# A change to a kernel

A Trainium2 kernel in Tile. Each change is traced through the code before it is run; then its result is given, and at the end why.

## The inputs

From the reference program:

~~~python
D_MODEL = 1024
BATCH = 1
SEQ = 256
DEPTH = 2
GRID_W = 64
CTX_LEN = 256
HEAD_DIM = 64
A_HEADS = 6
A_KV_HEADS = 2
WINDOW = 128
B_HEADS = 4
NA_ROWS = 8
NA_COLS = 16
C_HEADS = 6
C_KV_HEADS = 2
MIX_WIDTH = (A_HEADS + B_HEADS + C_HEADS) * HEAD_DIM
Q_BLOCK = 128
ROPE_BASE = 10000.0
N_EXPERTS = 16
N_EXPERT_GROUPS = 4
TOP_K = 2
D_EXPERT = 512
EXPERT_BLOCK = 512
N_MOD = 6
LN_EPS = 1e-6
QK_EPS = 1e-6
NEG_INF = -1e30
DEEPNORM_ALPHA = (2 * DEPTH) ** 0.25
DEEPNORM_BETA = (8 * DEPTH) ** -0.25
PROJ_SIZES = (A_HEADS * HEAD_DIM, A_KV_HEADS * HEAD_DIM, A_KV_HEADS * HEAD_DIM,
              B_HEADS * HEAD_DIM, B_HEADS * HEAD_DIM, B_HEADS * HEAD_DIM,
              C_HEADS * HEAD_DIM, C_KV_HEADS * HEAD_DIM, C_KV_HEADS * HEAD_DIM)
PROJ_WIDTH = sum(PROJ_SIZES)
VALUE_SLOTS = (2, 5, 8)
kernel_name = 'hybrid_dit_parallel_heads_grouped_moe'
_drawn_inputs = setup_inputs
def setup_inputs(seed: int = 0) -> dict:
    key = jax.random.key(seed)
    ks = jax.random.split(key, 21)
    nrm = jax.random.normal
    f32 = jnp.float32
    col_scale = np.concatenate([np.full((s,), DEEPNORM_BETA if i in VALUE_SLOTS else 1.0, np.float32)
                                for i, s in enumerate(PROJ_SIZES)])
    return {
        'x': nrm(ks[0], (BATCH, SEQ, D_MODEL), f32),
        'c': nrm(ks[1], (BATCH, D_MODEL), f32),
        'ctx': nrm(ks[2], (BATCH, CTX_LEN, D_MODEL), f32),
        'c_ctx': nrm(ks[3], (D_MODEL,), f32),
        'w_in': nrm(ks[4], (DEPTH, D_MODEL, PROJ_WIDTH), f32) * (D_MODEL ** -0.5) * jnp.asarray(col_scale),
        'w_out': nrm(ks[5], (DEPTH, MIX_WIDTH, D_MODEL), f32) * (MIX_WIDTH ** -0.5 * DEEPNORM_BETA),
        'sink': 0.5 * nrm(ks[6], (DEPTH, A_HEADS), f32),
        'rpb': 0.1 * nrm(ks[7], (DEPTH, B_HEADS, 2 * NA_ROWS - 1, 2 * NA_COLS - 1), f32),
        'q_gain': 1.0 + 0.05 * nrm(ks[8], (DEPTH, HEAD_DIM), f32),
        'k_gain': 1.0 + 0.05 * nrm(ks[9], (DEPTH, HEAD_DIM), f32),
        'w_ada': nrm(ks[10], (DEPTH, D_MODEL, N_MOD * D_MODEL), f32) * (0.1 * D_MODEL ** -0.5),
        'b_ada': 0.01 * nrm(ks[11], (DEPTH, N_MOD * D_MODEL), f32),
        'ln1_g': 1.0 + 0.05 * nrm(ks[12], (DEPTH, D_MODEL), f32),
        'ln1_b': 0.01 * nrm(ks[13], (DEPTH, D_MODEL), f32),
        'ln2_g': 1.0 + 0.05 * nrm(ks[14], (DEPTH, D_MODEL), f32),
        'ln2_b': 0.01 * nrm(ks[15], (DEPTH, D_MODEL), f32),
        'w_router': nrm(ks[16], (D_MODEL, N_EXPERTS), f32) * (D_MODEL ** -0.5),
        'router_bias': 0.01 * nrm(ks[17], (N_EXPERTS,), f32),
        'w1': nrm(ks[18], (DEPTH, N_EXPERTS, D_MODEL, D_EXPERT), f32) * (D_MODEL ** -0.5),
        'w3': nrm(ks[19], (DEPTH, N_EXPERTS, D_MODEL, D_EXPERT), f32) * (D_MODEL ** -0.5),
        'w2': nrm(ks[20], (DEPTH, N_EXPERTS, D_EXPERT, D_MODEL), f32) * (D_EXPERT ** -0.5 * DEEPNORM_BETA),
    }
def setup_inputs(seed=0):
    import zlib
    import numpy as np
    out = dict(_drawn_inputs(seed))
    spreads = {}
    factors = {'sink': 38.277, 'rpb': 22.873, 'q_gain': 8.0, 'k_gain': 5.395}
    for name, (base, spread) in spreads.items():
        noise = np.random.default_rng([zlib.crc32(name.encode()), seed]).standard_normal(out[name].shape)
        drawn = base * np.exp(spread * noise) if base else spread * noise
        out[name] = jnp.asarray(drawn.astype(out[name].dtype))
    for name, factor in factors.items():
        out[name] = (out[name] * factor).astype(out[name].dtype)
    return out
~~~

## The kernel

This version passes the check below. Parts that the changes do not touch are left out, as marked.

~~~python
from contextlib import ExitStack
import numpy as np
import concourse.bass as bass
import concourse.tile as tile
from concourse import mybir
from concourse._compat import with_exitstack
F32 = mybir.dt.float32
F32R = mybir.dt.float32r
BF16 = mybir.dt.bfloat16
I32 = mybir.dt.int32
U32 = mybir.dt.uint32
AF = mybir.ActivationFunctionType
ALU = mybir.AluOpType
AX = mybir.AxisListType
PSUM = bass.MemoryType.PSUM
DRAM = bass.MemoryType.DRAM
P = 128
D = 1024
KT = 8
L = 2
NT_LAT = 2
GRID_W = 64
N_TOK = 512
HD = 64
NE = 16
DE = 512
CAP = (112, 64)
ALPHA = float((2 * L) ** 0.25)
EPS = 1e-6
# ... lines 30 to 38 stand in the diff
for _n, _w in (("ident", 128), ("bmask", 64), ("cosx", 128), ("sinx", 128), ("iota", 128), ("ebase0", 16), ("ebase1", 16), ("obase0", 16), ("obase1", 16),
               ("ig", 4), ("ie", 16), ("aux", 4), ("tri", 128), ("maskA", 256), ("ones", 128)):
    if _n == "tri":
        N_KEEP = _off
    CONSTS[_n] = (_off, _w)
# ... lines 44 to 79 left out
def layers(ctx: ExitStack, tc: tile.TileContext, x_in, x_ctx, c_in, w_in, w_out, w_ada, rows_in, lnv, sink, gains, rpbp,
           w_router, rbias, w1, w3, w2, consts, ln2c, out, dbg=None):
    nc = tc.nc
    V, S, G, T = nc.vector, nc.scalar, nc.gpsimd, nc.tensor
    def dump(name, ap):
        if dbg is not None and name in dbg:
            nc.sync.dma_start(dbg[name], ap)
    cpool = ctx.enter_context(tc.tile_pool(name="const", bufs=1))
    xpool = ctx.enter_context(tc.tile_pool(name="xs", bufs=1))
    ring = ctx.enter_context(tc.tile_pool(name="ring", bufs=RING_A))
    wsp = ctx.enter_context(tc.tile_pool(name="wsp", bufs=3))
    sm = ctx.enter_context(tc.tile_pool(name="sm", bufs=6))
# ... lines 92 to 101 left out
    cosx = cc("cosx").rearrange("p (t d) -> p t d", t=2)
    sinx = cc("sinx").rearrange("p (t d) -> p t d", t=2)
    cbf = cpool.tile([P, P + N_CONST - N_KEEP], BF16, name="cbf")
    G.tensor_copy(cbf[:, :P], ident)
    with tc.tile_pool(name="ctmp", bufs=1) as ctmp:
# ... lines 107 to 128 left out
    V.memset(epsc, EPS)
    csil = cpool.tile([P, KT, 32], F32, name="csil")
    V.memset(csil, 0.0)
    S.activation(out=csil[:, :, 0:2], in_=cT, func=AF.Silu)
    lncol = cpool.tile([P, 2, KT], F32, name="lncol")
    G.dma_start(lncol, ln2c)
    def unit(src, pool=ring, tag="w"):
        t = pool.tile([P, 2048], F32, tag=tag, name="w")
        nc.sync.dma_start(t, src)
        return t
    def split_w(w, n=1024):
        h = wsp.tile([P, n], F32R, tag="wh", name="wh")
        lo = wsp.tile([P, n], F32R, tag="wl", name="wl")
        S.copy(h, w)
        V.tensor_tensor(out=lo, in0=w, in1=h.bitcast(F32), op=ALU.subtract)
        return h, lo
    def mm3(out_, ah, al, bh, bl, start, stop):
        T.matmul(out_, ah, bh, start=start, stop=False)
# ... lines 147 to 163 stand in the diff
    def norm(r, dst):
        st = sm.tile([P, 2, 6], F32, tag="bnst", name="st")
        for j in range(2):
            V.bn_stats(out=st[:, j], in_=r[:, j * 512:(j + 1) * 512])
        mv = sm.tile([P, 2], F32, tag="bnmv", name="mv")
        V.bn_aggr(out=mv, in_=st)
        sd = sm.tile([P, 1], F32, tag="sd", name="sd")
        S.activation(out=sd, in_=mv[:, 1:2], func=AF.Sqrt, bias=epsc)
        ve = sm.tile([P, 1], F32, tag="ve", name="ve")
        V.tensor_scalar(out=ve, in0=mv[:, 1:2], scalar1=EPS, scalar2=None, op0=ALU.add)
        y = sm.tile([P, 1], F32, tag="ny", name="y")
        V.reciprocal(y, sd)
        a = sm.tile([P, 1], F32, tag="na", name="a")
        V.scalar_tensor_tensor(out=a, in0=y, scalar=y, in1=ve, op0=ALU.mult, op1=ALU.mult)
        V.tensor_scalar(out=a, in0=a, scalar1=-0.5, scalar2=1.5, op0=ALU.mult, op1=ALU.add)
        V.tensor_tensor(out=y, in0=y, in1=a, op=ALU.mult)
        V.tensor_scalar(out=dst, in0=r, scalar1=mv[:, 0:1], scalar2=y, op0=ALU.subtract, op1=ALU.mult)
    def bcast(bcp, src_row):
        t = bcp.tile([P, D], F32, tag="bc", name="bc")
# ... lines 183 to 185 left out
    def spread_bias(lh):
        S.dma_start(toep[lh].rearrange("q r k -> r q k"),
# ... lines 188 to 193 left out
    ucol = [[cpool.tile([P, 2, KT], F32, name=f"ucol{l}{v}") for v in range(2)] for l in range(L)]
    def row_vec(l, v):
        t = adar.tile([P, 256], F32, tag="vec", name="vec")
        G.dma_start(t, rows_in[l, v].rearrange("(g c) -> g c", g=4).unsqueeze(1).broadcast_to([4, 32, 256]))
        return t
    def ada(l, v, ps, tag):
        base = row_vec(l, v)
# ... lines 201 to 207 stand in the diff
                             w[:, k * 1024 + g * 256:k * 1024 + g * 256 + 256], start=(k == 0), stop=(k == 1))
            if u == 0 and v in (1, 2, 4, 5):
                V.scalar_tensor_tensor(out=row, in0=acc[:, 0:256], scalar=1.0, in1=base, op0=ALU.add,
# ... lines 211 to 218 stand in the diff
                          acc[:, 0:256].rearrange("p (j g c) -> p g j c", j=2, g=4)[:, :, :, 0:2])
        elif v == 2:
            G.dma_start(modd[l][0], row)
        elif v == 3:
            keep["sh2"] = row
        elif v == 4:
            g2 = adar.tile([P, 256], F32, tag="row2", name="g2")
            V.tensor_tensor(out=g2, in0=row, in1=row_vec(l, 6), op=ALU.mult)
            G.dma_start(modd[l][1], g2)
            b2 = adar.tile([P, 256], F32, tag="row2", name="b2")
            V.tensor_tensor(out=b2, in0=row, in1=row_vec(l, 7), op=ALU.mult)
            V.tensor_tensor(out=b2, in0=b2, in1=keep["sh2"], op=ALU.add)
            G.dma_start(modd[l][2], b2)
        else:
            G.dma_start(modd[l][3], row)
# ... lines 234 to 247 stand in the diff
        n_q = n_out * P
# ... lines 249 to 255 stand in the diff
                wk = sa.enter_context(tc.tile_pool(name="wk", bufs=2, side="right"))
                att = xs if not last else xs[:, 2:4]
                heads = {"A": 6, "B": 4, "C": 6}
                col0 = {"A": 0, "B": 384, "C": 640}
                banks = {f"{g}{b}": (g, b, 0, heads[g]) for g in "ABC" for b in range(2)}
                if not last:
                    for g in "AC":
                        banks[g + "2"], banks[g + "3"] = (g, 2, 0, 4), (g, 2, 4, 6)
                    banks["B2"] = ("B", 2, 0, 4)
                pend = []
                bias = [None]
                nev = [0]
                def evac(out_, in_):
                    nev[0] += 1
                    if nev[0] % 2:
                        S.copy(out_, in_)
                    else:
                        V.tensor_copy(out_, in_)
                class Bank:
                    def __init__(self, key):
                        self.grp, self.b, self.h0, self.h1 = banks[key]
                        self.nb = 1 if self.b < 2 else 2
                        self.nh = self.h1 - self.h0
                        self.o = None
                        self.nm = sm.tile([P, self.nb, self.nh], F32, tag="nm", name="nm", bufs=3)
                        self.z = sm.tile([P, self.nb, self.nh], F32, tag="z", name="z", bufs=3)
                def scores(ps, bk, h):
                    grp, b, nb = bk.grp, bk.b, bk.nb
                    qk, nq = qkt[grp], heads[grp]
                    kv = h if grp == "B" else h % 2
                    kh, kl = nq + kv, nq + (8 - nq) + kv // 2
                    r = slice(64 * (kv % 2), 64 * (kv % 2) + 64)
                    s = ps.tile([P, 512], F32, tag="s", name="s")
                    i = h - bk.h0
                    for c in range(nb):
                        q = slice((b + c) * P, (b + c + 1) * P)
                        k = slice(0, 512) if nb == 1 else slice(256, 512)
                        so = s if nb == 1 else s[:, c * 256:(c + 1) * 256]
                        T.matmul(so, qk[:, h, q], qk[:, kh, k], start=True, stop=False)
                        T.matmul(so, qk[r, h, q], qk[r, kl, k], start=False, stop=nb == 2 or grp != "A")
                    if nb == 1 and grp == "A":
                        o = 128 * (1 - b)
                        T.matmul(s[:, o:o + 128], identb, maskb[:, b], start=False, stop=True)
                    if nb == 1 and grp == "B":
                        V.tensor_tensor(out=s[:, 0:256], in0=s[:, 0:256], in1=bias[0][:, b, h], op=ALU.add)
                    mx = sm.tile([P, 2], F32, tag="mx", name="mx")
                    V.reduce_max(out=mx[:, :nb], in_=s.rearrange("p (b k) -> p b k", b=nb), axis=AX.X)
                    scale = HD ** -0.5
                    nm = bk.nm[:, :, i]
                    if grp == "A":
                        V.tensor_scalar(out=nm, in0=mx[:, :nb], scalar1=-scale, scalar2=nsink[:, l * 6 + h:l * 6 + h + 1],
                                        op0=ALU.mult, op1=ALU.min)
                    else:
                        V.tensor_scalar(out=nm, in0=mx[:, :nb], scalar1=-scale, scalar2=None, op0=ALU.mult)
                    p_ = wk.tile([P, 512], F32, tag="p", name="p", bufs=3)
                    w = 512 // nb
                    for c in range(nb):
                        S.activation(out=p_[:, c * w:(c + 1) * w], in_=s[:, c * w:(c + 1) * w], func=AF.Exp,
                                     scale=scale, bias=bk.nm[:, c, i:i + 1], accum_out=bk.z[:, c, i:i + 1])
                    return p_
                def values(ps, po, bk, h, p_):
# ... lines 317 to 319 left out
                    if bk.o is None:
                        bk.o = po.tile([P, 512], F32, tag="o", name="o")
                    tp = ps.tile([P, 512], F32, tag="s", name="ptp")
# ... lines 323 to 327 left out
                    for c in range(nb):
                        oc = (c * nh + i) * HD
                        for k in range(nk):
                            T.matmul(bk.o[:, oc:oc + HD], pt[:, (c * nk + k) * P:(c * nk + k + 1) * P],
                                     vt[:, (2 * (nb - 1)) + k, v0:v0 + HD], start=(k == 0), stop=(k == nk - 1))
                    if h < bk.h1 - 1:
                        return
                    if bk.grp == "A":
                        es = sm.tile([P, nb, nh], F32, tag="es", name="es", bufs=2)
                        V.tensor_tensor(out=es, in0=bk.nm, in1=sinkb[:, l * 6 + bk.h0:l * 6 + bk.h1][:, None, :].to_broadcast(
                            [P, nb, nh]), op=ALU.add)
                        S.activation(out=es, in_=es, func=AF.Exp)
                        V.tensor_tensor(out=bk.z, in0=bk.z, in1=es, op=ALU.add)
                    rz = sm.tile([P, nb, nh], F32, tag="rz", name="rz", bufs=2)
                    V.reciprocal(rz, bk.z)
                    c0 = col0[bk.grp] + bk.h0 * HD
                    V.tensor_tensor(
                        out=att[:, bk.b:bk.b + nb, c0:c0 + nh * HD].rearrange("p c (h d) -> p c h d", d=HD),
                        in0=bk.o[:, :nb * nh * HD].rearrange("p (c h d) -> p c h d", c=nb, d=HD),
                        in1=rz.unsqueeze(3).to_broadcast([P, nb, nh, HD]), op=ALU.mult)
# ... lines 348 to 360 stand in the diff
                    ctab = sp.enter_context(tc.tile_pool(name="ctab", bufs=1, side="right")).tile(
                        [P, 2, 4, HD], F32, name="ctab")
                    wp = sp.enter_context(tc.tile_pool(name="wp", bufs=2, side="right"))
                    pp = sp.enter_context(tc.tile_pool(name="pp", bufs=4, space=PSUM))
# ... lines 365 to 372 stand in the diff
                        for t in range(2):
                            for i, tab in enumerate((cosx, sinx)):
                                G.tensor_tensor(out=ctab[:, t, 2 * qk + i], in0=tab[:, t],
                                                in1=gainb[:, l, 2 * qk + i], op=ALU.mult)
                    for r in range(2):
                        for k2 in range(4):
                            tp = ps.tile([P, 512], F32, tag="s", name="xtp")
                            for k in range(2):
                                for t in range(2):
                                    kt = 2 * k2 + k
                                    T.transpose(tp[:, (2 * k + t) * P:(2 * k + t + 1) * P],
                                                xs[:, 2 * r + t, kt * P:(kt + 1) * P], ident)
                            uf = wp.tile([P, 512], F32, tag="wa", name="uf")
                            for k in range(2):
                                kt = 2 * k2 + k
                                a = slice(k * 256, (k + 1) * 256)
                                sc, sh = ucol[l][0][:, r, kt:kt + 1], ucol[l][1][:, r, kt:kt + 1]
                                if k == 0:
                                    S.activation(out=uf[:, a], in_=tp[:, a], func=AF.Identity, scale=sc, bias=sh)
                                else:
                                    V.tensor_scalar(out=uf[:, a], in0=tp[:, a], scalar1=sc, scalar2=sh, op0=ALU.mult,
                                                    op1=ALU.add)
                            ufv = uf.rearrange("p (k c) -> p k c", k=2)
                            hh = uth[:, 2 * k2:2 * k2 + 2, r * 256:(r + 1) * 256]
                            S.copy(hh, ufv)
                            V.tensor_tensor(out=utl[:, 2 * k2:2 * k2 + 2, r * 256:(r + 1) * 256], in0=ufv,
                                            in1=hh.bitcast(F32), op=ALU.subtract)
                    dump(f"uth{l}", uth.bitcast(F32))
                    def rope(src, t, h0, h1, ca, sn):
                        n = h1 - h0
                        sh = src[:, h0 * HD:h1 * HD]
                        t1 = wp.tile([P, 512], F32, tag="wa", name="t1")
                        t2 = wp.tile([P, 512], F32, tag="wb", name="t2")
                        V.tensor_tensor(out=t1[:, :n * HD].rearrange("p (h d) -> p h d", d=HD),
                                        in0=sh.rearrange("p (h d) -> p h d", d=HD),
                                        in1=ca[:, None, :].to_broadcast([P, n, HD]), op=ALU.mult)
                        V.tensor_tensor(out=t2[:, :n * HD].rearrange("p (h s d) -> p h s d", s=2, d=32),
                                        in0=sh.rearrange("p (h s d) -> p h s d", s=2, d=32)[:, :, ::-1, :],
                                        in1=sn.rearrange("p (s d) -> p s d", s=2)[:, None].to_broadcast([P, n, 2, 32]),
# ... lines 412 to 453 stand in the diff
                            sv = src[:, :kc].rearrange("p (i x d) -> p i x d", x=2, d=HD)
                            qv = hl[:, :2 * kc].rearrange("p (i x d) -> p i x d", x=4, d=HD)
                            hh = qv[:, :, 0::3]
                            S.copy(hh, sv)
                            V.tensor_tensor(out=qv[:, :, 1:3], in0=sv, in1=hh.bitcast(F32), op=ALU.subtract)
                        kd = 2 * kc + nk * 2 * HD
                        sv = src[:, kc:512].rearrange("p (h d) -> p h d", d=HD)
                        hh = hl[:, 2 * kc:kd].rearrange("p (h x d) -> p h x d", x=2, d=HD)
                        S.copy(hh, sv.unsqueeze(2).to_broadcast([P, nk, 2, HD]))
                        V.tensor_tensor(out=hl[:, kd:kd + nk * HD].rearrange("p (h d) -> p h d", d=HD), in0=sv,
                                        in1=hh[:, :, 0].bitcast(F32), op=ALU.subtract)
                        a = 0 if lo == 0 else nq
                        n = 8 + nk // 2
                        while a < n:
                            m = min(4, n - a)
                            tp = ps.tile([P, 512], F32R, tag="s", name="qtp")
                            for i in range(m):
                                T.transpose(tp[:, i * P:(i + 1) * P], hl[:, (a + i) * P:(a + i + 1) * P], identr)
# ... lines 472 to 522 stand in the diff
                    ps = sp.enter_context(tc.tile_pool(name="ps_b", bufs=6, space=PSUM))
                    po = sp.enter_context(tc.tile_pool(name="po_b", bufs=2, space=PSUM))
                    oth = upool.tile([P, KT, n_q], F32R, tag="uth", name="oth")
                    otl = upool.tile([P, KT, n_q], F32R, tag="utl", name="otl")
                    bt = wk2.tile([P, 2, 4, 256], F32, name="bias")
                    for b in range(2):
                        for r2 in range(2):
                            r = 2 * b + r2
                            nc.sync.dma_start(
                                bt[64 * r2:64 * r2 + 64, b],
                                toep[l * 4:l * 4 + 4, :, 3 - r:7 - r].rearrange("h q r k -> q h (r k)"))
                    bv = bt.rearrange("p b h (k c) -> p (b h k) c", c=64)
# ... lines 535 to 546 stand in the diff
                            for k in range(4):
                                T.transpose(tp[:, k * P:(k + 1) * P], att[:, t, (a + k) * P:(a + k + 1) * P], ident)
                            tv = tp.rearrange("p (k c) -> p k c", c=P)
                            oh = oth[:, a:a + 4, t * P:(t + 1) * P]
                            S.copy(oh, tv)
                            V.tensor_tensor(out=otl[:, a:a + 4, t * P:(t + 1) * P], in0=tv, in1=oh.bitcast(F32),
                                            op=ALU.subtract)
                        if not last:
                            S.dma_start(xs[:, t], (x_in if t < 2 else x_ctx)[:, t % 2])
                    if l > 0:
                        lg, lb = [wk2.tile([P, D], F32, name=f"lnb{i}") for i in range(2)]
                        for i, tl in enumerate((lg, lb)):
                            G.dma_start(tl.rearrange("p (g c) -> p g c", g=4), ln_row(l - 1, 2 + i))
                        for t in range(n_out):
                            G.tensor_tensor(out=xs[:, t], in0=xs[:, t], in1=lg, op=ALU.mult)
                            G.tensor_tensor(out=xs[:, t], in0=xs[:, t], in1=lb, op=ALU.add)
            ringb = sb.enter_context(tc.tile_pool(name="ringb", bufs=RING_B, side="right"))
            bcp = st.enter_context(tc.tile_pool(name="bc", bufs=5))
            tmp = st.enter_context(tc.tile_pool(name="tmp", bufs=2))
            units = [unit(w_out[l, u]) for u in range(4)]
            u2d = dpool.tile([n_out * P, D], F32, name=f"u2d{l}")
            aff = sm.tile([P, n_out, NE], F32, tag="aff", bufs=1, name="aff")
            with ExitStack() as sp:
                pp = sp.enter_context(tc.tile_pool(name="po", bufs=5, space=PSUM))
                pt2 = sp.enter_context(tc.tile_pool(name="po2", bufs=2, space=PSUM))
                pr_ = sp.enter_context(tc.tile_pool(name="po3", bufs=1, space=PSUM))
                for grp in ([(0,), (1,)] if last else [(0, 1), (2, 3)]):
                    acc = {(t, n): pp.tile([P, 512], F32, tag="acc", name="oacc") for t in grp for n in range(2)}
                    for kt in range(KT):
                        wh, wl = split_w(units[kt // 2][:, (kt % 2) * 1024:(kt % 2) * 1024 + 1024])
                        for t in grp:
                            for n in range(2):
                                mm3(acc[t, n], oth[:, kt, t * P:(t + 1) * P], otl[:, kt, t * P:(t + 1) * P],
                                    wh[:, n * 512:(n + 1) * 512], wl[:, n * 512:(n + 1) * 512],
                                    start=(kt == 0), stop=(kt == 7))
                    r = grp[0] // 2
                    if grp[0] % 2 == 0:
                        g1, gg, bb = bcast(bcp, mod_row(l, 0, r)), bcast(bcp, mod_row(l, 1, r)), bcast(bcp, mod_row(l, 2, r))
                        lg, lb = bcast(bcp, ln_row(l, 0)), bcast(bcp, ln_row(l, 1))
                    for t in grp:
                        z = tmp.tile([P, D], F32, tag="z", name="z")
                        for n in range(2):
                            V.tensor_tensor(out=z[:, n * 512:(n + 1) * 512], in0=acc[t, n],
                                            in1=g1[:, n * 512:(n + 1) * 512], op=ALU.mult)
                        V.scalar_tensor_tensor(out=z, in0=xs[:, t], scalar=ALPHA, in1=z, op0=ALU.mult, op1=ALU.add)
                        norm(z, z)
                        u2 = tmp.tile([P, D], F32, tag="u2", name="u2", bufs=1)
                        V.tensor_tensor(out=u2, in0=z, in1=gg, op=ALU.mult)
                        V.tensor_tensor(out=u2, in0=u2, in1=bb, op=ALU.add)
                        nc.sync.dma_start(u2d[t * P:(t + 1) * P], u2)
                        G.tensor_tensor(out=xs[:, t], in0=z, in1=lg, op=ALU.mult)
                        G.tensor_tensor(out=xs[:, t], in0=xs[:, t], in1=lb, op=ALU.add)
                        lgt = pr_.tile([P, 512], F32, tag="lgt", name="lgt")
                        for hf in range(2):
                            tp = pt2.tile([P, 512], F32, tag="tp", name="u2p")
                            for k in range(4):
                                kt = hf * 4 + k
                                T.transpose(tp[:, k * P:(k + 1) * P], u2[:, kt * P:(kt + 1) * P], ident)
                            ut = tmp.tile([P, 512], F32, tag="u2t", name="ut")
                            S.copy(ut, tp)
                            for k in range(4):
                                kt = hf * 4 + k
                                T.matmul(lgt[:, 0:NE], ut[:, k * P:(k + 1) * P], wr[:, kt], start=(kt == 0),
# ... lines 610 to 617 stand in the diff
    def route(l, aff, nt, mp, ps):
        cap = CAP[l]
        sh = [P, nt, NE]
        tt = lambda nm, shape=sh, dt=F32: mp.tile(shape, dt, name=nm)
        sel = tt("sel")
        gs, g2 = tt("gs", [P, nt, 8]), tt("g2", [P, nt, 4])
        G.memset(gs, 4 * NEG)
        V.tensor_tensor(out=sel, in0=aff, in1=rbb[:, None, :].to_broadcast(sh), op=ALU.add)
        s4 = sel.rearrange("p t (g e) -> p (t g) e", e=4)
        hi, lo = tt("hi", [P, nt * 4, 2]), tt("lo", [P, nt * 4, 2])
        V.tensor_tensor(out=hi, in0=s4[:, :, 0::2], in1=s4[:, :, 1::2], op=ALU.max)
        V.tensor_tensor(out=lo, in0=s4[:, :, 0::2], in1=s4[:, :, 1::2], op=ALU.min)
        g2f = g2.rearrange("p t g -> p (t g)")
        h1 = tt("h1", [P, nt * 4])
        V.tensor_tensor(out=h1, in0=hi[:, :, 0], in1=hi[:, :, 1], op=ALU.min)
        V.tensor_tensor(out=g2f, in0=lo[:, :, 0], in1=lo[:, :, 1], op=ALU.max)
        V.tensor_tensor(out=hi[:, :, 0], in0=hi[:, :, 0], in1=hi[:, :, 1], op=ALU.max)
        V.tensor_tensor(out=g2f, in0=g2f, in1=h1, op=ALU.max)
        V.tensor_tensor(out=gs[:, :, 0:4], in0=hi[:, :, 0].rearrange("p (t g) -> p t g", g=4), in1=g2, op=ALU.add)
# ... lines 637 to 647 left out
        V.tensor_tensor(out=off, in0=cc("ig")[:, None, :].to_broadcast([P, nt, 4]),
                        in1=gi[:, :, 0:1].to_broadcast([P, nt, 4]), op=ALU.not_equal)
        V.scalar_tensor_tensor(out=s4, in0=off.rearrange("p t g -> p (t g)").unsqueeze(2).to_broadcast([P, nt * 4, 4]),
                               scalar=NEG, in1=s4, op0=ALU.mult, op1=ALU.add)
# ... lines 652 to 659 left out
        V.tensor_tensor(out=ohb, in0=ohs[0], in1=ohs[1], op=ALU.add)
        pp = ps.tile([P, 512], F32, tag="ix", name="posp")
# ... lines 662 to 668 left out
        V.tensor_scalar(out=posm, in0=ohb, scalar1=-1.0, scalar2=4096.0, op0=ALU.add, op1=ALU.mult)
        V.tensor_tensor(out=posm, in0=posm, in1=pp[:, 0:nt * NE].rearrange("p (t e) -> p t e", e=NE), op=ALU.add)
# ... lines 671 to 703 left out
    class Experts:
# ... lines 705 to 723 left out
        def transposed(self, src, n, tag):
            kk, cap, m2 = n // P, self.cap, self.m2
            h = m2.tile([P, kk, P], F32R, tag=tag + "h", name="h")
            lo = m2.tile([P, kk, P], F32R, tag=tag + "l", name="lo")
            for a in range(0, kk, 4):
                tp = self.ps2.tile([P, 512], F32, tag="tp", name="tp")
# ... lines 730 to 736 left out
        def up(self, m, x, us):
# ... lines 738 to 740 left out
            for u in range(2):
                for q in range(2):
                    wh, wl = split_w(us[u][:, q * 1024:(q + 1) * 1024])
                    for k in range(2):
                        kt = u * 4 + q * 2 + k
# ... lines 746 to 755 left out
        def result(self, hs, us, dst):
            cap = self.cap
            hh, hlo = self.transposed(hs, DE, "g")
            acc = [self.ps1.tile([P, 512], F32, tag=f"y{n}", name="yacc") for n in range(2)]
            for k in range(4):
                wh, wl = split_w(us[k // 2][:, (k % 2) * 1024:(k % 2) * 1024 + 1024])
# ... lines 762 to 768 left out
    def moe(l, ringb, u2d, aff, nt, sb, ahead):
# ... lines 770 to 772 left out
        with ExitStack() as st:
            mp = st.enter_context(tc.tile_pool(name="moe", bufs=1))
            with ExitStack() as sp:
                m2 = sp.enter_context(tc.tile_pool(name="moe2", bufs=2))
                ps1 = sp.enter_context(tc.tile_pool(name="ps1", bufs=1, space=PSUM))
                ps2 = sp.enter_context(tc.tile_pool(name="ps2", bufs=2, space=PSUM))
# ... lines 779 to 813 left out
            with tc.If(over > cap):
                with ExitStack() as so:
                    m2 = so.enter_context(tc.tile_pool(name="over", bufs=1))
                    mo = so.enter_context(tc.tile_pool(name="over1", bufs=1))
                    ps1 = so.enter_context(tc.tile_pool(name="ops1", bufs=1, space=PSUM))
                    ps2 = so.enter_context(tc.tile_pool(name="ops2", bufs=2, space=PSUM))
                    ex = Experts(l, nt, u2d, m2, ps1, ps2, 1)
                    ydo = dpool.tile([NE, n_ov, D], F32, name=f"ydo{l}")
                    with tc.For_i(0, NE, 1) as e:
# ... lines 823 to 829 left out
                        pc = mo.tile([P, nt], F32, name="pc")
# ... lines 831 to 850 left out
            for t in range(nt):
                y0, y1 = ys[t]
                S.mul(y0, y0, gates[0][:, t:t + 1])
                V.scalar_tensor_tensor(out=y0, in0=y1, scalar=gates[1][:, t:t + 1], in1=y0, op0=ALU.mult, op1=ALU.add)
                V.tensor_tensor(out=y0, in0=y0, in1=bcs[t // 2], op=ALU.mult)
                V.scalar_tensor_tensor(out=y0, in0=xs[:, t], scalar=ALPHA, in1=y0, op0=ALU.mult, op1=ALU.add)
                if l < L - 1:
                    norm(y0, xs[:, t])
                else:
                    z = tmp.tile([P, D], F32, tag="z", name="z")
                    norm(y0, z)
                    V.tensor_tensor(out=z, in0=z, in1=bcs[-2], op=ALU.mult)
                    V.tensor_tensor(out=z, in0=z, in1=bcs[-1], op=ALU.add)
                    nc.sync.dma_start(out[t * P:(t + 1) * P], z)
            dump(f"x2_{l}", xs)
    for l in range(L):
        with ExitStack() as sb:
# ... lines 868 to 874 stand in the diff
    deint = np.concatenate([np.arange(0, HD, 2), np.arange(1, HD, 2)])
    swap = np.concatenate([np.arange(1, HD, 2), np.arange(0, HD, 2)])
    head = lambda base, h, perm: base + h * HD + perm
    plain = np.arange(HD)
# ... lines 879 to 901 left out
    vec = np.concatenate([f("b_ada").reshape(L, 6, D), f("ln1_g")[:, None], f("ln1_b")[:, None]], 1)
# ... lines 903 to 920 left out
def kernel(**inputs):
# ... lines 922 to 926 left out
    for name in ORDER:
        a = np.ascontiguousarray(arr[name])
        feeds[f"in_{name}_dram"] = a
        args.append(nc.dram_tensor(f"in_{name}_dram", a.shape, mybir.dt.from_np(a.dtype), kind="ExternalInput").ap())
    args.append(nc.dram_tensor("out_0_dram", (256, D), F32, kind="ExternalOutput").ap())
# ... lines 932 to 935 left out
~~~

## The check

Each version is built for the chip and then run in the instruction-level simulator with its race detector on. The run must end, and the outputs must be finite and agree with the reference within bounds. A version can fail by a data race, a semaphore race, a deadlock, NaN or inf, wrong values, a read of memory that it has not written, or a refusal by the build. The simulator fills memory that was never written with NaN and refuses most reads of bytes that still belong to an earlier tile. Tile gives a tile its slot at its first write; tiles of one tag take their slots in the order in which the code first writes them, while other ready work may be reordered; a deadlock over slots is found when the kernel is built.

## Change 1, to the kernel above

~~~diff
--- before.py
+++ after.py
@@ -30,9 +30,9 @@
 NEG = -1e30
 RPB_W = 127
 BIG_TOK = 16384.0
-RING_A = 4
+RING_A = 3
 ADA_EARLY = 4
-RING_B = 6
+RING_B = 7
 A_ORDER = (0, 3, 1, 4, 2, 5)
 CONSTS = {}
 _off = 0
@@ -147,17 +147,17 @@
         T.matmul(out_, ah, bl, start=False, stop=False)
         T.matmul(out_, al, bh, start=False, stop=stop)
     def rsqrt(v, n):
-        yi = sm.tile([P, n], I32, tag="rs_i", name="yi")
+        yi = sm.tile([P, n], I32, tag="rs_i", bufs=2, name="yi")
         V.tensor_scalar(out=yi, in0=v.bitcast(I32), scalar1=1, scalar2=None, op0=ALU.logical_shift_right)
-        y = sm.tile([P, n], F32, tag="rs_y", name="y")
+        y = sm.tile([P, n], F32, tag="rs_y", bufs=2, name="y")
         V.tensor_scalar(out=y.bitcast(I32), in0=yi, scalar1=-1.0, scalar2=float(0x5F3759DF), op0=ALU.mult,
                         op1=ALU.add)
         for _ in range(3):
-            a = sm.tile([P, n], F32, tag="rs_a", name="a")
+            a = sm.tile([P, n], F32, tag="rs_a", bufs=2, name="a")
             V.tensor_tensor(out=a, in0=y, in1=y, op=ALU.mult)
-            b = sm.tile([P, n], F32, tag="rs_b", name="b")
+            b = sm.tile([P, n], F32, tag="rs_b", bufs=2, name="b")
             V.scalar_tensor_tensor(out=b, in0=a, scalar=-0.5, in1=v, op0=ALU.mult, op1=ALU.mult)
-            y2 = sm.tile([P, n], F32, tag="rs_y", name="y2")
+            y2 = sm.tile([P, n], F32, tag="rs_y", bufs=2, name="y2")
             V.scalar_tensor_tensor(out=y2, in0=b, scalar=1.5, in1=y, op0=ALU.add, op1=ALU.mult)
             y = y2
         return y
@@ -201,7 +201,7 @@
         row = adar.tile([P, 256], F32, tag="row", name="row")
         for u in range(4):
             w = unit(w_ada[l, v, u])
-            acc = ps.tile([P, 512], F32, tag=tag, name="ada")
+            acc = ps().tile([P, 512], F32, tag=tag, name="ada")
             for k in range(2):
                 for g in range(4):
                     T.matmul(acc[32 * g:32 * g + 32, 0:256], csil[:, 2 * u + k],
@@ -211,8 +211,10 @@
                                        op1=ALU.add)
             else:
                 V.tensor_tensor(out=row, in0=acc[:, 0:256], in1=base if u == 0 else row, op=ALU.add)
+            if u < 3:
+                yield
         if v < 2:
-            acc = ps.tile([P, 512], F32, tag=tag, name="adat")
+            acc = ps().tile([P, 512], F32, tag=tag, name="adat")
             for j in range(2):
                 T.transpose(acc[:, j * 128:(j + 1) * 128], row[:, j * 128:(j + 1) * 128], ident)
             V.tensor_copy(ucol[l][1 - v].rearrange("p r (g j) -> p g j r", g=4),
@@ -234,14 +236,21 @@
     first_units = []
     keep = {}
     adar = ctx.enter_context(tc.tile_pool(name="adar", bufs=2))
-    def one_ada(ps, tag, a, v):
-        ada(a, v, ps, tag)
-        if (a, v) == (1, 1):
-            sc, sh = ucol[1]
-            t = sm.tile([P, 2, KT], F32, tag="fold", name="fold")
-            V.tensor_tensor(out=t, in0=sc, in1=lncol[:, 1][:, None, :].to_broadcast([P, 2, KT]), op=ALU.mult)
-            V.tensor_tensor(out=sh, in0=sh, in1=t, op=ALU.add)
-            V.tensor_tensor(out=sc, in0=sc, in1=lncol[:, 0][:, None, :].to_broadcast([P, 2, KT]), op=ALU.mult)
+    def ada_steps(ps, tag, todo):
+        for a, v in todo:
+            yield from ada(a, v, ps, tag)
+            if (a, v) == (1, 1):
+                fold_norm()
+            yield
+    def all_of(steps):
+        for _ in steps:
+            pass
+    def fold_norm():
+        sc, sh = ucol[1]
+        t = sm.tile([P, 2, KT], F32, tag="fold", name="fold")
+        V.tensor_tensor(out=t, in0=sc, in1=lncol[:, 1][:, None, :].to_broadcast([P, 2, KT]), op=ALU.mult)
+        V.tensor_tensor(out=sh, in0=sh, in1=t, op=ALU.add)
+        V.tensor_tensor(out=sc, in0=sc, in1=lncol[:, 0][:, None, :].to_broadcast([P, 2, KT]), op=ALU.mult)
     def pre_moe(l, sb):
         last = l == L - 1
         n_out = 2 if last else 4
@@ -249,7 +258,8 @@
         with ExitStack() as st:
             upool = st.enter_context(tc.tile_pool(name="upool", bufs=1))
             with ExitStack() as sa:
-                ada_todo = [(l, v) for v in range(2 if l == 0 else ADA_EARLY, 6)]
+                now = {}
+                more_ada = ada_steps(lambda: now["ps"], "s", [(l, v) for v in range(2 if l == 0 else ADA_EARLY, 6)])
                 ap_ = sa.enter_context(tc.tile_pool(name="attn", bufs=1, side="right"))
                 qkt = {}
                 vt = ap_.tile([P, 4, 512], F32, name="vt")
@@ -348,13 +358,14 @@
                 def drain(ps, po, keep_n):
                     while len(pend) > keep_n:
                         values(ps, po, *pend.pop(0))
-                def attend(ps, po, key, depth):
-                    if key not in banks:
-                        return
-                    bk = Bank(key)
-                    for h in range(bk.h0, bk.h1):
-                        pend.append((bk, h, scores(ps, bk, h)))
-                        drain(ps, po, depth)
+                def blocks(keys, depth):
+                    for key in keys:
+                        if key in banks:
+                            bk = Bank(key)
+                            for h in range(bk.h0, bk.h1):
+                                pend.append((bk, h, scores(now["ps"], bk, h)))
+                                drain(now["ps"], now["po"], depth)
+                                yield
                 uth = upool.tile([P, KT, N_TOK], F32R, tag="uth", name="uth")
                 utl = upool.tile([P, KT, N_TOK], F32R, tag="utl", name="utl")
                 with ExitStack() as sp:
@@ -365,8 +376,7 @@
                     ps = sp.enter_context(tc.tile_pool(name="ps", bufs=3, space=PSUM))
                     po = sp.enter_context(tc.tile_pool(name="po", bufs=1, space=PSUM))
                     if l == 0:
-                        one_ada(ps, "s", 0, 1)
-                        one_ada(ps, "s", 0, 0)
+                        all_of(ada_steps(lambda: ps, "s", [(0, 1), (0, 0)]))
                         nc.sync.dma_start(xs[:, 0:2], x_in)
                         nc.sync.dma_start(xs[:, 2:4], x_ctx)
                     for qk in range(2):
@@ -412,42 +422,30 @@
                                         op=ALU.mult)
                         V.tensor_tensor(out=t1[:, :n * HD], in0=t1[:, :n * HD], in1=t2[:, :n * HD], op=ALU.add)
                         return t1
-                    def finish(grp, t, acc, lo):
-                        if grp == "V":
-                            S.copy(vt[:, t], acc)
-                            return
+                    def finish(grp, t, src, lo, rs=None):
                         nq = heads[grp]
                         nk = 8 - nq
                         kc = nq * HD
-                        src = acc
+                        if grp not in qkt:
+                            qkt[grp] = ap_.tile([P, 10, N_TOK], F32R, tag="qkC" if grp == "C" else "qkAB",
+                                                name=f"qk{grp}")
                         if grp == "A" and t < 2:
-                            src = rope(acc, t, 0, 8, cosx[:, t], sinx[:, t])
+                            src = rope(src, t, 0, 8, cosx[:, t], sinx[:, t])
                         elif grp == "C":
-                            src = qt = wp.tile([P, 512], F32, tag="wc", name="qt", bufs=1)
-                            n0 = lo // HD
-                            sq = wp.tile([P, 512], F32, tag="wb", name="sq")
-                            S.activation(out=sq[:, lo:], in_=acc[:, lo:], func=AF.Square)
-                            ss = sm.tile([P, 8], F32, tag="ss", name="ss")
-                            V.tensor_reduce(out=ss[:, n0:], in_=sq[:, lo:].rearrange("p (h d) -> p h d", d=HD),
-                                            axis=AX.X, op=ALU.add)
-                            V.tensor_scalar(out=ss[:, n0:], in0=ss[:, n0:], scalar1=1.0 / HD, scalar2=EPS,
-                                            op0=ALU.mult, op1=ALU.add)
-                            rs = rsqrt(ss[:, n0:], 8 - n0)
                             for h0, h1, i in ((0, 6, 0), (6, 8, 2)):
-                                if h0 < n0:
+                                if h0 * HD < lo:
                                     continue
                                 n = h1 - h0
-                                dst = qt[:, h0 * HD:h1 * HD].rearrange("p (h d) -> p h d", d=HD)
+                                dst = src[:, h0 * HD:h1 * HD].rearrange("p (h d) -> p h d", d=HD)
                                 if t < 2:
-                                    t1 = rope(acc, t, h0, h1, ctab[:, t, i], ctab[:, t, i + 1])
+                                    t1 = rope(src, t, h0, h1, ctab[:, t, i], ctab[:, t, i + 1])
                                     t1 = t1[:, :n * HD].rearrange("p (h d) -> p h d", d=HD)
                                 else:
-                                    t1 = acc[:, h0 * HD:h1 * HD].rearrange("p (h d) -> p h d", d=HD)
-                                    V.tensor_tensor(out=dst, in0=t1,
+                                    V.tensor_tensor(out=dst, in0=dst,
                                                     in1=gainb[:, l, i][:, None, :].to_broadcast([P, n, HD]),
                                                     op=ALU.mult)
                                     t1 = dst
-                                V.tensor_tensor(out=dst, in0=t1, in1=rs[:, h0 - n0:h1 - n0].unsqueeze(2).to_broadcast(
+                                V.tensor_tensor(out=dst, in0=t1, in1=rs[:, t * 8 + h0:t * 8 + h1].unsqueeze(2).to_broadcast(
                                     [P, n, HD]), op=ALU.mult)
                         hl = wp.tile([P, 1280], F32R, tag="hl", name="hl")
                         if lo == 0:
@@ -472,51 +470,74 @@
                             evac(qkt[grp][:, a:a + m, t * P:(t + 1) * P],
                                  tp[:, :m * P].rearrange("p (i c) -> p i c", c=P))
                             a += m
-                    accs = {}
-                    def project(grp, u):
-                        ci = "VABC".index(grp)
-                        lo = [0, 0] + [0 if not last or grp == "V" else 256 if grp == "B" else 384] * 2
-                        if u == 0:
-                            accs[grp] = [pp.tile([P, 512], F32, tag="pp", name=f"pj{t}") for t in range(4)]
-                        acc = accs[grp]
-                        w = first_units.pop(0) if first_units else unit(w_in[l, ci * 2 + u])
-                        for q in range(2):
-                            wh, wl = split_w(w[:, q * 1024:(q + 1) * 1024])
-                            for k in range(2):
-                                kt = u * 4 + q * 2 + k
-                                for t in range(4):
-                                    a, b = k * 512 + lo[t], k * 512 + 512
-                                    mm3(acc[t][:, lo[t]:], uth[:, kt, t * P:(t + 1) * P],
-                                        utl[:, kt, t * P:(t + 1) * P], wh[:, a:b], wl[:, a:b],
-                                        start=(kt == 0), stop=(kt == 7))
-                        if u == 1:
-                            if grp != "V":
-                                qkt[grp] = ap_.tile([P, 10, N_TOK], F32R, tag="qkC" if grp == "C" else "qkAB",
-                                                    name=f"qk{grp}")
+                    lows = {g: [0, 0] + [0 if not last or g == "V" else 256 if g == "B" else 384] * 2 for g in "VABC"}
+                    def project(grp):
+                        lo = lows[grp]
+                        acc = [pp.tile([P, 512], F32, tag="pp", name=f"pj{t}") for t in range(4)]
+                        for kt in range(KT):
+                            if kt % 4 == 0:
+                                w = first_units.pop(0) if first_units else unit(w_in[l, "VABC".index(grp) * 2 + kt // 4])
+                            if kt % 2 == 0:
+                                q = kt % 4 // 2
+                                wh, wl = split_w(w[:, q * 1024:(q + 1) * 1024])
                             for t in range(4):
-                                finish(grp, t, acc[t], lo[t])
-                    def next_ada(ps):
-                        if ada_todo:
-                            one_ada(ps, "s", *ada_todo.pop(0))
-                    for g in "VA":
-                        for u in range(2):
-                            project(g, u)
+                                a, b = kt % 2 * 512 + lo[t], kt % 2 * 512 + 512
+                                mm3(acc[t][:, lo[t]:], uth[:, kt, t * P:(t + 1) * P],
+                                    utl[:, kt, t * P:(t + 1) * P], wh[:, a:b], wl[:, a:b],
+                                    start=(kt == 0), stop=(kt == 7))
+                            if kt < KT - 1:
+                                yield
+                        if grp == "V":
+                            for t in range(4):
+                                evac(vt[:, t], acc[t])
+                            yield
+                            return
+                        if grp != "B":
+                            for t in range(4):
+                                c = wp.tile([P, 512], F32, tag="wc", name="pc", bufs=4)
+                                evac(c[:, lo[t]:], acc[t][:, lo[t]:])
+                                acc[t] = c
+                        rs = None
+                        if grp == "C":
+                            ss = sm.tile([P, 4, 8], F32, tag="ss", name="ss", bufs=1)
+                            if last:
+                                V.memset(ss, 1.0)
+                            for t in range(4):
+                                sq = wp.tile([P, 512], F32, tag="wb", name="sq")
+                                S.activation(out=sq[:, lo[t]:], in_=acc[t][:, lo[t]:], func=AF.Square)
+                                V.tensor_reduce(out=ss[:, t, lo[t] // HD:],
+                                                in_=sq[:, lo[t]:].rearrange("p (h d) -> p h d", d=HD), axis=AX.X,
+                                                op=ALU.add)
+                            ss = ss.rearrange("p t h -> p (t h)")
+                            V.tensor_scalar(out=ss, in0=ss, scalar1=1.0 / HD, scalar2=EPS, op0=ALU.mult, op1=ALU.add)
+                            rs = rsqrt(ss, 32)
+                        todo.extend((grp, t, acc[t], lo[t], rs) for t in range(4))
+                        yield
+                    todo = []
+                    def tidy():
+                        if todo:
+                            finish(*todo.pop(0))
+                    now.update(ps=ps, po=po)
+                    all_of(project("V"))
+                    all_of(project("A"))
                     if l == 0:
                         for lh in range(L * 4):
                             spread_bias(lh)
-                    attend(ps, po, "A0", 1)
-                    project("C", 0)
-                    next_ada(ps)
-                    attend(ps, po, "A1", 1)
-                    project("C", 1)
-                    next_ada(ps)
-                    attend(ps, po, "A2", 1)
-                    attend(ps, po, "A3", 1)
-                    project("B", 0)
-                    next_ada(ps)
-                    attend(ps, po, "C0", 1)
-                    project("B", 1)
-                    next_ada(ps)
+                    ab = blocks(("A0", "A1", "A2", "A3"), 1)
+                    for i, _ in enumerate(project("C")):
+                        if i < 4:
+                            tidy()
+                        elif i < KT - 1:
+                            next(ab, None)
+                    for i, _ in enumerate(project("B")):
+                        if i < 4:
+                            tidy()
+                        next(ab, None)
+                    for _ in ab:
+                        next(more_ada, None)
+                    for _ in blocks(("C0", "C1"), 1):
+                        tidy()
+                        next(more_ada, None)
                     drain(ps, po, 0)
                 with ExitStack() as sp:
                     wk2 = sp.enter_context(tc.tile_pool(name="wk2", bufs=1, side="right"))
@@ -535,12 +556,11 @@
                     G.tensor_scalar(out=bv, in0=bv, scalar1=HD ** 0.5, scalar2=None, op0=ALU.mult)
                     G.tensor_tensor(out=bv, in0=bv, in1=cc("bmask")[:, None, :].to_broadcast([P, 32, 64]), op=ALU.add)
                     bias[0] = bt
-                    for key in ("C1", "B0", "B1", "C2", "C3", "B2"):
-                        attend(ps, po, key, 2)
-                        next_ada(ps)
+                    now.update(ps=ps, po=po)
+                    for _ in blocks(("B0", "B1", "C2", "C3", "B2"), 2):
+                        next(more_ada, None)
                     drain(ps, po, 0)
-                    while ada_todo:
-                        next_ada(ps)
+                    all_of(more_ada)
                     for t in range(n_out):
                         for a in range(0, KT, 4):
                             tp = ps.tile([P, 512], F32, tag="s", name="otp")
@@ -610,8 +630,7 @@
                                          stop=(kt == 7))
                         S.activation(out=aff[:, t], in_=lgt[:, 0:NE], func=AF.Sigmoid)
                 if l == 0:
-                    for v in range(ADA_EARLY):
-                        one_ada(pt2, "tp", 1, v)
+                    all_of(ada_steps(lambda: pt2, "tp", [(1, v) for v in range(ADA_EARLY)]))
                 dump(f"x1_{l}", xs)
                 dump(f"aff{l}", aff)
         return ringb, u2d, aff
@@ -868,7 +887,7 @@
             ringb, u2d, aff = pre_moe(l, sb)
             def ahead():
                 if l == 0:
-                    first_units.extend(unit(w_in[1, u]) for u in (0, 1, 2, 3, 6))
+                    first_units.extend(unit(w_in[1, u]) for u in (0, 1, 2, 3, 6)[:RING_A])
             moe(l, ringb, u2d, aff, 2 if l == L - 1 else 4, sb, ahead)
 def arrange(inp):
     f = lambda n: np.asarray(inp[n])
~~~

### Trace

1. The hunks in diff order.
   - `RING_A` goes 4 to 3 and `RING_B` 6 to 7: the slot counts of the pools `ring` and `ringb`, tag `w`, [128, 2048] F32, 8192 B per partition each.
   - `rsqrt`: tags `rs_i`, `rs_y`, `rs_a`, `rs_b` get `bufs=2`; the width becomes 32.
   - `ada` becomes a generator with `ps()`; it yields after u = 0, 1, 2.
   - `one_ada` becomes `ada_steps`, `all_of` and `fold_norm`.
   - `pre_moe`: `ada_todo` becomes `more_ada`, with the PSUM pool looked up in `now`.
   - `attend` becomes the generator `blocks`.
   - The layer 0 start runs `all_of(ada_steps(...))` for (0, 1) and (0, 0).
   - `finish` takes `src` and `rs`, and allocates `qkt[grp]` at its first call.
   - `project` becomes a generator; it copies A and C accumulators into `wc` (`bufs=4`), computes `rs` for four tiles at once, and queues `todo`.
   - The schedule interleaves projection, `tidy`, attention and ada.
   - The second attention phase starts at B0; C1 moved to the first.
   - The layer 1 early ada goes through `all_of`.
   - `ahead` prefetches `(0, 1, 2, 3, 6)[:RING_A]`.

2. Space. In the MoE phase `ring` + `ringb` hold 3 + 7 = 10 units, as 4 + 6 did. In attention `ring` gives back 8192 B, while `wc` grows from 1 x 2048 B to 4 x 2048 B, that is +6144 B. The small tiles are 128 B wide, and the `rs_*` counts fall from 6 to 2. In the w_out phase `ringb` is already open beside `ring`, and the sum of both is again ten units. Growth is nil or negative at the large pools, so no overflow comes from this.

3. `rsqrt` with two slots. `y` lives until `y2` is written; the next trip writes the third `rs_y` tile, whose slot is that of the first `y`, last read by the first `y2` instruction. Each trip needs only the current and next `rs_y`. `rs_a` and `rs_b` are consumed in their own trip. `rs` is afterwards read by `finish` for C at four later tidies; no other `rsqrt` call is printed until the next layer's C. Closed by `y = y2`.

4. `ss` in layer 1. `lows["C"]` is [0, 0, 384, 384], so tiles 2 and 3 write only heads 6 and 7. Heads 0 to 5 would be unwritten when `V.tensor_scalar(out=ss, in0=ss, ...)` reads all 32 columns. `if last: V.memset(ss, 1.0)` writes them first. `rs[:, t * 8 + h0:t * 8 + h1]` matches the layout `p t h`.

5. Tidy order. `project("C")` yields for kt = 0..6 and once at the end, i = 0..7. At i = 0..3 four A items are finished; at i = 4, 5, 6 `next(ab)` runs. Thus A scores begin after all four token tiles of `qkA` are written. At the last resume C extends `todo`, when A's four `wc` tiles already have all their readers earlier in the code, so C's four `wc` writes can take the slots. In `project("B")` i = 0..3 finishes C; i = 0..7 advances A eight times. Layer 0 has 6 + 6 + 4 + 2 = 18 A heads: 3 + 8 = 11 done, 7 left for `for _ in ab`. `qkB` shares tag `qkAB` with `qkA`; its first write comes at the first tidy of the C0/C1 loop, after every A score. The pending value step reads `p_` and `vt`, not `qkt`. No cycle here.

6. B keeps its four PSUM accumulators in `pp`, which has 4 slots, until `tidy` in the C0/C1 loop. Those are 12 steps, the first 4 of which empty `todo`. Nothing else allocates from `pp` meanwhile, and the pool closes after that. B's split `V.tensor_tensor(... in0=sv, in1=hh.bitcast(F32))` has one PSUM input and one SBUF input, which the Trainium skill's PSUM page allows (at most one tensor input from PSUM).

7. Does `more_ada` carry a PSUM tile across a pool change? After each `acc` the read into `row` stands before `yield`; only `row` and `base`, in `adar`, stay live. The last `acc` is allocated by `ps()` at resume, so it comes from the current pool. `all_of(more_ada)` finishes inside the second phase. Closed.

8. C in `finish`, in place. For t < 2 `rope` reads `src` into `t1`/`t2` and then `dst` is written from `t1`; for t >= 2 gain and `rs` are applied elementwise onto `dst`. The values match the old formula, and `Square` still reads the unmodified copy because `project` issues it before the item enters `todo`.

9. `ahead`. With three slots the list becomes units 0, 1, 2, consumed as V0, V1, A0. A1 is then `unit(w_in[l, 1 * 2 + 1])`, index 3. The sequence agrees, and each unit is dead after its two splits.

10. Other users of `ring` with 3 slots. In `ada` each `w` is read at once by its matmuls. The unchanged output projection has `units = [unit(w_out[l, u]) for u in range(4)]`, which takes the default `pool=ring, tag="w"`. That is four live tiles in three slots. Is each released before the fourth is needed?
   - Layer 0 loops `for grp in ... [(0, 1), (2, 3)]`, and inside each group `split_w(units[kt // 2][...])` for kt = 0..7.
   - Group (0, 1): kt = 0, 1 read units[0], 2, 3 units[1], 4, 5 units[2], 6, 7 units[3].
   - Group (2, 3) reads units[0] again at kt = 0, 1, and so on to units[3].
   - So the last readers of units[0], units[1] and units[2] all lie in the second group. Layer 1 has `[(0,), (1,)]`, the same pattern.

11. Slots by hand. The DMAs of units[0], [1], [2] take the three slots once earlier `w` tiles are released. The DMA `nc.sync.dma_start(t, src)` of units[3] needs one of these freed. The earliest that can be freed is units[0], after the group (2, 3) splits at kt = 0 and 1.

12. Can those splits run ahead of group (0, 1)'s kt = 6, since ready work may be reordered? `split_w` writes `wh` and `wl` from `wsp`, and tiles of one tag are first written in code order. The second group's kt = 0 `wh` is the ninth; the seventh is `S.copy(h, w)` of group one's kt = 6, which reads units[3]. The seventh must therefore come before the ninth, and the `wsp` count of 3 cannot bypass that order.

13. The cycle: units[3]'s load waits for the release of units[0]; that release waits for the ninth `wh`; the ninth follows the seventh; the seventh waits for units[3]'s load. The old value `RING_A = 4` gave exactly the four slots. The enlarged `RING_B` does not help, because `units` does not pass `ringb`.

14. Weighing. The attention interleaving, the PSUM lifetimes, the `ss` memset and the prefetch all close. The four `w_out` units in three `ring` slots, re-read by a second group, cannot be scheduled on any order, already in layer 0. A slot cycle is found when the kernel is built, before any value is computed. The forecast is a deadlock.

Verdict before the run: it deadlocks (chance of passing: 3 in 100).

### Result

The version deadlocked.

~~~text
DeadlockException: Deadlock detected!
Tile w_2558 (needed by I-2559, InstDMACopy from kernel.py::137) is waiting for a slot of tag 'w' (without tag= or offset=, a tile's tag is its name) of pool 'ring' (bufs=3); all of that tag's slots are held by w_2552, w_2554, w_2556.
Tile bc_2945 (needed by I-2946, InstDMACopy from kernel.py::183) is waiting for a slot of tag 'bc' (without tag= or offset=, a tile's tag is its name) of pool 'bc' (bufs=5); all of that tag's slots are held by bc_2703, bc_2705, bc_2707, bc_2709, bc_2711.
Tile vec_3169 (needed by I-3170, InstDMACopy from kernel.py::197) is waiting for a slot of tag 'vec' (without tag= or offset=, a tile's tag is its name) of pool 'adar' (bufs=2); all of that tag's slots are held by vec_3055, vec_3110.
Tile w_3849 (needed by I-3850, InstDMACopy from kernel.py::137) is waiting for a slot of tag 'wb' of pool 'ringb' (bufs=7); all of that tag's slots are held by w_3422, w_3485, w_3545, w_3592, w_3667, w_3727, w_3774.
If the tiles on a line above must be live at the same time, raise bufs= for their tag or give some of them another tag.
  line 951, in kernel: with tile.TileContext(nc, schedule_with_timeline_sim=True) as tc:
~~~

## Trying a fix

Steps 10 to 13 found it: w_2558 is units[3], refused because w_2552, w_2554 and w_2556 hold all three slots of `ring`. The repair must keep four `w_out` units live; `ringb` has seven slots under tag `wb` and is already open, so `RING_A = 3` can stay.

~~~diff
--- before.py
+++ after.py
@@ -584,5 +584,5 @@
             bcp = st.enter_context(tc.tile_pool(name="bc", bufs=5))
             tmp = st.enter_context(tc.tile_pool(name="tmp", bufs=2))
-            units = [unit(w_out[l, u]) for u in range(4)]
+            units = [unit(w_out[l, u], ringb, "wb") for u in range(4)]
             u2d = dpool.tile([n_out * P, D], F32, name=f"u2d{l}")
             aff = sm.tile([P, n_out, NE], F32, tag="aff", bufs=1, name="aff")
~~~

Four of seven `wb` slots hold the units through both groups in both layers, so the slot cycle is gone, and the waits on `bc`, `vec` and the expert units should clear behind it. The message names tag `wb` in `ringb`, so no space is added. Expert units come later in code order and can wait for the releases. The remaining risk is a fault in the interleaved attention or the left-out expert loads that the build stop hid. Chance of passing: 87 in 100.

The patched version passed the check.

The pass confirms the slot cycle: only the home of the four units changed, and the version was built and simulated, not run on a chip. The patch cures the fault for the check and keeps `RING_A = 3`. It gives up `ring` as a home for these loads, and `ringb` opens only after attention; until group two releases them, three `wb` slots remain for expert loads. Loading the units anew in each group, not tested, would also fit three slots, so the repair did not have to keep four units live, as the try says.

## Why change 1 failed

Rule: tiles of one tag are first written in code order, so group two's `wh` for kt = 0 cannot pass group one's for kt = 6. The rule is Tile's, stated with the check. `RING_A = 4` protected the unchanged line `units = [unit(w_out[l, u]) for u in range(4)]` before the change: each of the four tiles that both groups read had its own slot. The other waits in the message were knock-on, since the patched version passes with those lines unchanged.

On a chip. The build stops while the instructions are being ordered, so no program exists and nothing reaches a chip.

The trace in hindsight. The forecast of a deadlock was right; steps 10 to 13 decided it, and they hold.

Step 7 is false in "only `row` and `base`, in `adar`, stay live": through the yields of v = 4, `keep["sh2"]`, the row of v = 3, is live too, while `base` is last read at u = 0, before the first yield. Both rows fit the two slots of tag `row`, so its conclusion stands. Step 1 gives tag `w` for both pools, but the message shows that the tag in `ringb` is `wb`; the slot counts and the forecast do not depend on it.

The build stopped before running anything, so the first result settles none of the doubts about values in steps 4 and 8. The patched version keeps those lines and passed the check.

To carry over. When a change lowers the slot count of a shared pool, list every caller that takes its slots, by default or by name, including unchanged ones, and count the tiles it holds at once. Tiles re-read by a later loop pass stay live until that pass.
